# A change to a kernel

A Trainium2 kernel in raw Bass. Each change is traced through the code before it is run; then its result is given, and at the end why.

## The inputs

From the reference program:

~~~python
D_MODEL = 1024
BATCH = 1
SEQ = 512
DEPTH = 1
CTX_LEN = 256
GRID_W = 64
HEAD_DIM = 128
N_Q_HEADS = D_MODEL // HEAD_DIM
N_KV_HEADS = N_Q_HEADS // 4
GQA_GROUP = N_Q_HEADS // N_KV_HEADS
ROPE_AXIS_DIM = HEAD_DIM // 2
ROPE_THETA = 10000.0
Q_BLOCK = 128
CONV_DIM = D_MODEL
CONV_WIDTH = 31
PEER_HEADS = 8
PEER_N_KEYS = 128
PEER_EXPERTS = PEER_N_KEYS * PEER_N_KEYS
PEER_TOPK = 16
PEER_KEY_DIM = 256
PEER_HALF = PEER_KEY_DIM // 2
PEER_CHUNK = 128
N_MOD = 6
EPS = 1e-6
Q_W = N_Q_HEADS * HEAD_DIM
KV_W = N_KV_HEADS * HEAD_DIM
IN_SPLITS = (Q_W, Q_W + KV_W, Q_W + 2 * KV_W, Q_W + 2 * KV_W + 2 * CONV_DIM, Q_W + 2 * KV_W + 2 * CONV_DIM + D_MODEL)
IN_W = IN_SPLITS[-1] + D_MODEL
HEAD_DIM_2 = 64
MOBA_HEADS = D_MODEL // 128
MOBA_WIDTH = MOBA_HEADS * HEAD_DIM_2
DIFF_HEADS = D_MODEL // 256
DIFF_QK_WIDTH = DIFF_HEADS * 2 * HEAD_DIM_2
DIFF_VDIM = 2 * HEAD_DIM_2
DIFF_WIDTH = DIFF_HEADS * DIFF_VDIM
MIX_WIDTH = MOBA_WIDTH + DIFF_WIDTH
MOBA_BLOCK = 256
def setup_inputs(seed=0):
    out = dict(first_inputs(seed))
    for name, value in second_inputs(seed + 1).items():
        if name != "x":
            out[name + "_2"] = value
    return out
def setup_inputs(seed=0):
    import zlib
    import numpy as np
    out = dict(_drawn_inputs(seed))
    spreads = {}
    factors = {'ctx': 4.842,
     'b_mod': 3.986,
     'norm1_g': 3.053,
     'q_norm_g': 8.0,
     'k_norm_g': 8.0,
     'conv_b': 8.0,
     'conv_ln_g': 2.921,
     'conv_ln_b': 8.0,
     'norm_g_2': 4.241,
     'moba_q_norm_2': 8.0,
     'moba_k_norm_2': 8.0,
     'diff_q_norm_2': 7.897,
     'diff_k_norm_2': 8.0,
     'lambda_q1_2': 4.359,
     'lambda_k1_2': 3.419,
     'lambda_q2_2': 3.068,
     'lambda_k2_2': 8.0,
     'diff_subln_2': 24.776}
    for name, (base, spread) in spreads.items():
        noise = np.random.default_rng([zlib.crc32(name.encode()), seed]).standard_normal(out[name].shape)
        drawn = base * np.exp(spread * noise) if base else spread * noise
        out[name] = __import__('jax').numpy.asarray(drawn.astype(out[name].dtype))
    for name, factor in factors.items():
        out[name] = (out[name] * factor).astype(out[name].dtype)
    return out
~~~

## The kernel

This version passes the check below. Parts that the changes do not touch are left out, as marked.

~~~python
from collections import namedtuple
from contextlib import ExitStack
import numpy as np
import concourse.bass as bass
from concourse import mybir
F32 = mybir.dt.float32
F32R = mybir.dt.float32r
U32 = mybir.dt.uint32
ALU = mybir.AluOpType
ACT = mybir.ActivationFunctionType
AX = mybir.AxisListType.X
T = 512
# ... lines 13 to 19 left out
NG = 32
NPARK = 16
NT = 384
# ... lines 23 to 29 left out
for _name, _n in (("bmod", 48), ("n1", 8), ("n2", 8), ("convb", 8), ("lng", 8),
                  ("lnb", 8), ("ng2", 8), ("mqg", 1), ("mkg", 1), ("dqg", 1), ("dkg", 1),
                  ("taps", 31 * 8)):
    VEC[_name] = (_at, _n)
    _at += _n
# ... lines 35 to 37 left out
for _name, _n in (("qg", 128), ("kg", 128), ("subln", 128),
                  ("lq1", 64), ("lk1", 64), ("lq2", 64), ("lk2", 64)):
    ROW[_name] = (_at, _n)
    _at += _n
# ... lines 42 to 50 left out
def stream_plan():
# ... lines 52 to 55 left out
    for i, w in enumerate(("w_ao", "w_co", "w_o", "w_pq")):
# ... lines 57 to 59 left out
    p += [("u", j) for j in range(4 * NPARK)]
    for m in range(NPARK):
        for w, g in (("u", NPARK + m), ("v", m), ("v", NPARK + m)):
# ... lines 63 to 67 left out
CH = {key: n for n, key in enumerate(PLAN)}
RING = {}
for _n, _key in enumerate(PLAN):
    if _key[0] != "w_mod":
        RING[_n] = len(RING)
BY_RING = list(RING)
V_ORDER = [g for m in range(NPARK) for g in (m, NPARK + m)]
GATHERED = [0]
for _m in range(NPARK):
    for _n in range(12):
# ... lines 78 to 83 stand in the diff
        3: [4, 5, 6, 7], 7: [4, 5, 6, 7]}
FILL = {0: [("proj", 4, 0)], 1: [("proj", 4, 1)], 2: [("proj", 4, 2)], 3: [("q2", 4)],
        4: [("proj", 5, 0, 2, 0)], 5: [("proj", 5, 1, 2, 1)], 6: [("proj", 5, 2, 2, 2)], 7: [("norm", 2)],
        8: [("turn", 2, 0), ("turn", 2, 1), ("turn", 2, 2), ("turn", 2, 3), ("q2", 5)],
        9: [("proj", 6, 0, 3, 0)], 10: [("proj", 6, 1, 3, 1)], 11: [("proj", 6, 2, 3, 2)], 12: [("norm", 3)],
        13: [("turn", 3, 0), ("turn", 3, 1), ("turn", 3, 2), ("turn", 3, 3)], 14: [("v2", 6)],
# ... lines 90 to 109 left out
def psum_plan():
    uses, n_full, n_free = {}, [0] * 8, [0] * 8
    def use(tag, b, reads=1, fulls=1):
        need = n_free[b]
        n_full[b] += fulls
        n_free[b] += reads
        uses[tag] = Use(b, n_full[b], need, n_free[b])
# ... lines 117 to 119 left out
        for tb in range(4):
# ... lines 121 to 125 left out
    for n, key in enumerate(EARLY):
# ... lines 127 to 135 left out
    for n, job in enumerate(attention_jobs()):
# ... lines 137 to 153 left out
    for tb in range(4):
        for i in range(2):
            use(("x1", tb, i), 4 + (2 * tb + i) % 4)
    for k in range(8):
        use(("h2", k), k % 4)
# ... lines 159 to 163 left out
    for j in range(4 * NPARK):
        use(("pk", j), 4 + j % 2)
    for tb in range(4):
# ... lines 167 to 170 left out
    for q in range(12):
        for t4 in range(8):
            use(("oh", q, t4), t4 % 4)
    for g in range(NPARK, NG):
        for j in range(4):
            use(("du", g, j), 6 + j % 2)
    for tb in range(3):
# ... lines 178 to 184 stand in the diff
        if g < 2:
            for blk in range(4):
                use(("tu", g, blk), PROJ[g][blk])
    n_ss = 0
    for step in SECOND:
        what, n = step[0], step[1]
# ... lines 191 to 210 left out
    for tb in range(4):
        use(("out", 1, tb), tb)
    return uses
USES = psum_plan()
def ring_plan():
    out, n_chunk = {}, 0
    def inner(n):
        nonlocal n_chunk
        n_chunk += 1
        out[n] = ("chunk", n_chunk)
    def last(key, tag):
        out[CH[key]] = (f"full{USES[tag].bank}", USES[tag].full)
    for n, key in enumerate(PLAN):
# ... lines 224 to 226 left out
        if w in ("w_qkv", "w_in2", "w_out2"):
            if key[2] < 3:
                inner(n)
            elif w == "w_qkv":
                last(key, ("v", 5) if i == 2 else ("q", i, 3))
            else:
                last(key, ("pj" if w == "w_in2" else "out", i, 3))
        elif w == "u":
            last(key, ("pk", i) if i < 4 * NPARK else ("du", i // 4, i % 4))
        elif w == "v":
            if i < 4 * NG - 1:
                inner(n)
            else:
                last(key, ("y2", 2, 1))
        elif w in ("w_ao", "w_co", "w_o"):
            last(key, (w[2:] if w != "w_o" else "wo", i))
        elif w == "w_pq":
            last(key, ("pq", i))
        elif key in EARLY:
            last(key, ("e", EARLY.index(key)))
    for n, job in enumerate(attention_jobs()):
        if job:
            last(job, ("j", n))
    return out
USED = ring_plan()
MODS = {n: i + 1 for i, n in enumerate(n for n, key in enumerate(PLAN) if key[0] == "w_mod")}
LATE = [CH["u", 52 + q] + 3 for q in range(12)]
DENSE = CH["u", 4 * NPARK]
LOW_DVE = set(LATE) | set(range(DENSE, DENSE + 12 * NPARK))
LOW = {}
_n = {"lo": 0, "lov": 0}
for _c in RING:
    _w = "lov" if _c in LOW_DVE else "lo"
    _n[_w] += 1
    LOW[_c] = (_w, _n[_w])
ROOTS = {name: n + 1 for n, name in enumerate(
    ["x", "ctx", "qn0", "qn1", "qn2", "kn", "qn3", "conv", "h20", "h21", "h22", "h23", "r1", "r2",
# ... lines 264 to 266 left out
SIGNALS = (
    "vecs", "ident", "iota", "rows", "cos", "sin", "ctx", "x", "crow", "crow1", "modw0", "modw1", "modw2", "modw3", "modw4", "modw5", "modw6", "modw7",
    "raw0", "raw1", "raw2", "raw3", "pkg0", "pkg1", "pkg2", "sga", "sgc", "x1", "keys", "pk0", "pk1", "pk2",
    "wd0", "wd1", "early_g0", "early_w0", "early_w1",
    "ga0", "ga1", "ga2", "ga3", "ga4", "ga5", "ga6", "wg0", "wg1", "gt0", "fin_g", "mrow", "out",
# ... lines 272 to 278 stand in the diff
    "wexp", "prodh", "pexp2", "sil", "tmh", "lam", "ltv", "sqd",
    "hcg", "hxg", "h2g", "h3g", "cRg", "ohA",
)
def build(nc, a, out):
    ctx = ExitStack()
    with ctx:
# ... lines 285 to 287 left out
        full = [s[f"full{i}"] for i in range(8)]
        free = [ctx.enter_context(nc.semaphore(f"s_free{i}")) for i in range(8)]
        bank = [ctx.enter_context(nc.psum_tensor(f"bank{i}", [128, 512], F32)) for i in range(8)]
        def at(name, kb, shape, dt=F32):
            return nc.alloc_sbuf_tensor_at(name, shape, dt, offset=BASE + int(kb * KB))
        FB = 136
        vecs = at("vecs", 0, [128, NVEC])
        mod = at("mod", 1.5, [128, 48, 2])
        ident = at("ident", 2, [128, 128])
# ... lines 297 to 305 left out
        XA, XB = (XAh, XAl), (XBh, XBl)
# ... lines 307 to 310 left out
        modw = [at(f"modw{i}", o, [128, 1024]) for i, o in enumerate(
# ... lines 312 to 329 left out
        pkg = [at(f"pkg{i}", FB + o, [128, 512]) for i, o in enumerate((58, 60, 34))]
        P1 = [at(f"P1_{i}", FB + o, [128, 768]) for i, o in enumerate((28, 31, 64))]
# ... lines 332 to 335 left out
        lu = [at(f"lu{i}", FB + 60 + 2 * i, [128, 512]) for i in range(4)]
        mu = at("mu", FB + 64, [128, 512])
        rsd = at("rsd", FB, [128, 512])
        x1 = at("x1", FB + 44, [128, 4, 1024])
        h2 = at("h2", FB + 28, [128, 4, 1024])
# ... lines 341 to 347 left out
        g2r = at("g2r", FB + 28, [128, 1024])
# ... lines 349 to 353 left out
        top = at("top", FB + 60, [128, 16, 16])
# ... lines 355 to 361 left out
        pk = [at(f"pk{i}", FB + o, [128, NT]) for i, o in enumerate((34, 42, 68))]
# ... lines 363 to 366 left out
        XGh, XGl = at("XGh", 104, [128, 8, NT], F32R), at("XGl", 116, [128, 8, NT], F32R)
        ohA = at("ohA", FB + 60, [128, NOH, 128])
        ohB = at("ohB", FB + 65.5, [128, NOH, 128])
        ga = [at(f"ga{i}", o, [128, 1024])
              for i, o in enumerate((FB + 60, FB + 64, FB + 32, FB + 36, FB + 40, 128, 132))]
        act0 = at("act0", FB + 71, [128, 128])
        y0 = at("y0", FB + 24, [128, 1024])
        yb = at("yb", FB, [128, 4, 1024])
        fg = at("fg", FB + 16, [128, 1024])
        jk3 = [at("jk3", FB + 20, [128, 1024]), at("jk4", FB + 24, [128, 1024])]
        qk2 = [at(f"qk2_{i}", FB + 8 * i, [128, 4, 512]) for i in range(4)]
        stg = at("stg", FB + 32, [128, 4, 512])
        sq2 = [at(f"sq2_{i}", o, [128, 256]) for i, o in enumerate((FB + 70.5, 135))]
        v2 = [at(f"v2_{i}", 104 + 8 * i, [128, 4, 512]) for i in range(2)]
        mixed = at("mixed", 120, [128, 4, 1024])
        mrow = at("mrow", FB + 60, [128, MROW])
        Pb = [at(f"Pb{i}", o, [128, 512]) for i, o in enumerate((FB + 62, FB + 64, FB + 66, FB + 68, 64, 66, 68, 70))]
        PT2 = [at("PT2_0", FB + 42, [128, 4, 128]), at("PT2_1", FB + 40, [128, 4, 128])]
# ... lines 385 to 390 left out
        ss3 = sml[:, 128:144]
        ss2 = sml[:, 144:176]
        lam = sml[:, 216:224]
        def vec(name, i=0, n=1):
            o = VEC[name][0] + i
            return vecs[:, o:o + n]
# ... lines 397 to 411 left out
        JOB = {n: CH[job] for n, job in enumerate(jobs) if job}
        GATES = [("e", 4 + m) for m in range(5)] + [("j", n) for n, job in enumerate(jobs) if job and job[0] == "w_g"]
        GATE_OF = {n: int(job[1]) for n, job in enumerate(jobs) if job and job[0] == "w_g"}
# ... lines 415 to 417 left out
        for cb in range(8):
            for part, key in enumerate((("w_u", 8 + cb), ("w_u", cb))):
                GLU[cb, part] = ("e", EARLY.index(key)) if cb < 2 else ("j", jobs.index(key))
        def sync_program(e):
# ... lines 422 to 475 left out
            e.dma_start(x1[:, :, :], a["x"].rearrange("(b p) d -> p b d", p=128)).then_inc(s["x1"], 16)
# ... lines 477 to 509 left out
            for m in range(NPARK):
                for j in range(4):
                    loads(CH["u", 4 * (NPARK + m) + j] + 4)
                for p in (2 * m + 2, 2 * m + 3):
                    if p < NG:
                        e.wait_ge(s["prod"], 4 * (p - 1))
                        load_weights(p, 0, 12, f"wg{p % 2}")
                        if p % 2 == 0:
# ... lines 518 to 520 left out
                            e.wait_ge(s["prodl"], 4 * (p - 1))
# ... lines 522 to 525 left out
            e.wait_ge(s["prodl"], 4 * NG)
            e.dma_start(fg[:, :], a["fin_g"].partition_broadcast(128)).then_inc(s["fin_g"], 16)
            e.wait_ge(s["h3v"], 5)
# ... lines 529 to 544 left out
        def tensor_program(e):
            def hold(tag):
                u = USES[tag]
                if u.need:
                    e.wait_ge(free[u.bank], u.need)
                return bank[u.bank], full[u.bank]
            def chunk(key):
                n = CH[key]
                low, count = LOW[n]
                e.wait_ge(s[low], count)
                r = RING[n] % NRING
                return Rh[:, r, :], Rl[:, r, :]
# ... lines 557 to 565 left out
            def gemm_T(key, X, tag, ready=None, t0=0):
                hi, lo = chunk(key)
# ... lines 568 to 574 left out
            def gemm_tok_chunk(key, q, work, X_of, ready=None):
                hi, lo = chunk(key)
                for n, tag in enumerate(work):
# ... lines 578 to 582 left out
                    for kk in range(2):
# ... lines 584 to 587 left out
                        tok = slice(tb * 128, tb * 128 + 128)
# ... lines 589 to 591 left out
                    elif n == len(work) - 1:
                        t.then_inc(s["chunk"], 1)
            def turned(name, src, nb, ready):
                for k in range(8):
                    o, done = hold((name, k))
                    if k == 0:
                        ready()
                    for tb in range(nb):
                        t = e.transpose(o[:, tb * 128:(tb + 1) * 128], src[:, tb, k * 128:(k + 1) * 128], ident[:, :])
                    t.then_inc(done, 1)
            def cs_ready():
                e.wait_ge(s["cs"], 2)
            def xs_ready():
                e.wait_ge(s["ident"], 16)
# ... lines 606 to 685 left out
            o, _ = hold(("var",))
# ... lines 687 to 714 left out
            def h2_ready():
                e.wait_ge(s["h2s"], 4)
# ... lines 717 to 727 left out
            for k in range(8):
# ... lines 729 to 731 left out
                for tb in range(4):
                    t = e.transpose(o[:, tb * 128:(tb + 1) * 128], h2[:, tb, k * 128:(k + 1) * 128], ident[:, :])
# ... lines 734 to 738 left out
            for m in range(16):
                gemm_T(("w_pq", m), XA, ("pq", m), (lambda k: blocks("h2", k)) if m == 0 else None)
                if m == 10:
                    e.wait_ge(s["diag"], 1)
                    for i in range(2):
                        o, done = hold(("g2", i))
# ... lines 745 to 748 left out
            def parked(j):
                hi, lo = chunk(("u", j))
                o, done = hold(("pk", j))
                for k in range(8):
                    c = slice(k * 128, k * 128 + 128)
                    t = mm3(o[:, 0:NT], hi[:, c], lo[:, c], XAh[:, k, 128:T], XAl[:, k, 128:T], k == 0, k == 7)
# ... lines 755 to 758 left out
            def park(j0, n):
                for j in range(j0, j0 + n):
                    for _ in parked(j):
                        pass
            def scores2(tb):
# ... lines 764 to 766 left out
                for q in range(4):
                    o, done = hold(("sc", tb, q))
# ... lines 769 to 773 left out
            def by_pair(tb):
                o, done = hold(("bp", tb))
                e.wait_ge(s["weigh"], tb + 1)
                for j in range(3):
                    t = e.transpose(o[:, j * 128:(j + 1) * 128], sel[:, j, :], ident[:, :])
# ... lines 779 to 788 left out
            for q in range(12):
                steps = parked(52 + q)
                for t4 in range(8):
                    o, done = hold(("oh", q, t4))
                    for r in range(4):
                        tok = 32 * q + 4 * t4 + r
                        slot = tok % NOH
                        if r % 2:
                            e.wait_ge(s["ohA"], tok // 2 + 1)
                        e.wait_ge(s["oh"], tok + 1)
                        t = e.matmul(o[:, r * 128:(r + 1) * 128], ohA[:, slot, :], ohB[:, slot, :], start=True, stop=True)
                    t.then_inc(done, 1)
                    next(steps)
# ... lines 802 to 808 stand in the diff
                    if first:
                        for i in range(2):
                            hold(("y2", tb, i))
                    tok = slice(tb * 128, tb * 128 + 128)
                    for i in range(2):
                        e.matmul(o[i][:, :], XGh[:, x, tok], hi[:, 512 * i:512 * i + 512], start=first, stop=False)
# ... lines 815 to 834 stand in the diff
            def turn2(kind, blk):
                o, done = hold(("tu", kind, blk))
                if blk == 0:
                    e.wait_ge(s["pmix"], kind + 1)
                for tb in range(4):
                    t = e.transpose(o[:, tb * 128:(tb + 1) * 128], stg[:, tb, blk * 128:(blk + 1) * 128], ident[:, :])
# ... lines 841 to 853 left out
            def turned_mixed(k):
                o, done = hold(("tm", k))
                e.wait_ge(s["gated"], 4 if k < 4 else 4 * (k - 2))
                for tb in range(4):
                    t = e.transpose(o[:, tb * 128:(tb + 1) * 128], mixed[:, tb, k * 128:(k + 1) * 128], ident[:, :])
# ... lines 859 to 863 left out
            def out_chunk(g, q):
                gemm_tok_chunk(("w_out2", g, q), q, [("out", g, tb) for tb in range(4)],
                               [(XA, tb) for tb in range(4)], mixed_ready if g == 0 else None)
            n_ss = 0
            for step in SECOND:
# ... lines 869 to 875 left out
                elif what in ("mA", "dA"):
# ... lines 877 to 879 left out
                    for half in range(2):
                        o, done = hold(("ss", n_ss))
# ... lines 882 to 890 left out
                elif what in ("mB", "dB"):
# ... lines 892 to 894 left out
                    o, done = hold(("tp", what[0], n, half))
# ... lines 896 to 899 left out
                    for k in range(qb + 1):
                        t = e.transpose(o[:, k * 128:(k + 1) * 128], P_[:, k * 128:(k + 1) * 128], ident[:, :])
                    t.then_inc(done, 1)
                elif what == "mC":
                    j, qb = n // 4, n % 4
                    o, done = hold(("ap", "m", n))
# ... lines 906 to 936 left out
        def scalar_program(e):
            split = 0
            def ahead(last):
                nonlocal split
                while split <= min(last, len(PLAN) - 1):
# ... lines 942 to 950 left out
                    e.activation(Rh[:, r % NRING, :], raw[:, n % NRAW, :], ACT.Copy).then_inc(s["hi"], 1)
# ... lines 952 to 954 left out
            def high(name, X, off, n, tmp, chunks=None):
                for k in range(8):
                    if chunks and k - 1 in chunks:
                        ahead(chunks[k - 1])
                    if name == "hx" and k == 3:
                        square_sums("ctx", cs, 4, 2, crow[:, 1, :])
                    u = USES[name, k]
                    e.wait_ge(free[u.bank], u.done)
                    e.activation(X[0][:, k, off:off + n], tmp[k % 4][:, 0:n], ACT.Copy).then_inc(s[name + "h"], 1)
            e.dma_start(ident[:, :], a["ident"]).then_inc(s["ident"], 16)
# ... lines 965 to 1085 left out
            def normed1(n):
                ks = sml[:, 104 + 8 * (n % 3):112 + 8 * (n % 3)]
                e.wait_ge(s["pinv"], n + 1)
                e.activation(P1[n % 3][:, :], P1[n % 3][:, :], ACT.Copy, scale=ks[:, 7:8]).then_inc(s["pnorm"], 1)
# ... lines 1090 to 1141 left out
            for b in range(4):
                u = USES["x1", b, 1]
                e.wait_ge(free[u.bank], u.done)
                if b:
                    e.wait_ge(s["sqd"], b)
                e.activation(jk2[:, :], x1[:, b, :], ACT.Square, accum_out=sml[:, 128 + 2 * b:129 + 2 * b]
                             ).then_inc(s["sqd"], 1)
                root(f"h2{b}", sml[:, 129 + 2 * b:130 + 2 * b])
            high("h2", XA, 0, 512, lu)
            def by_token(name, i, dst):
                u = USES[name, i]
                e.wait_ge(full[u.bank], u.full)
                e.activation(dst[:, 512 * i:512 * i + 512], bank[u.bank][:, :], ACT.Copy).then_inc(free[u.bank], 1)
# ... lines 1155 to 1173 left out
            def scores2(tb):
                if tb:
                    e.wait_ge(s["top"], tb)
# ... lines 1177 to 1199 left out
            for q in range(12):
                w = wb[q % 2]
                for t4 in range(8):
                    u = USES["oh", q, t4]
# ... lines 1204 to 1212 left out
                for t4 in range(4, 8):
                    e.wait_ge(free[t4 % 4], USES["oh", q, t4].done)
                e.dma_start(wd[q], w[:, :, :]).then_inc(s[f"wd{q % 2}"], 16)
            def weighed(p, j):
# ... lines 1217 to 1219 left out
                elif p >= 2:
                    read, count = USED[CH["v", 4 * V_ORDER[p - 2] + j]]
                    e.wait_ge(s[read], count)
                e.wait_ge(s["prod"], 4 * p + j + 1)
                e.activation(XGh[:, 4 * (p % 2) + j, :], gt[p % 2][:, j, :], ACT.Copy).then_inc(s["prodh"], 1)
            for m in range(NPARK):
                for j in range(4):
                    g = NPARK + m
                    ahead(CH["u", 4 * g + j] + 3)
                    if m == NPARK // 2 and j == 0:
# ... lines 1230 to 1235 left out
                    if m and j == 0:
                        e.wait_ge(s["prodl"], 8 * m)
# ... lines 1238 to 1241 left out
                        for i in range(4):
                            weighed(0, i)
                    if m == 0 or j == 0:
                        weighed(2 * m + 1, j if m == 0 else 3)
                for j in range(4):
# ... lines 1247 to 1271 stand in the diff
                if kind == 0 and blk == 0:
                    e.wait_ge(s["xn"], 4)
                gain = vec(("mqg", "mkg", "dqg", "dkg")[kind])
                e.activation(qk2[kind][:, blk, :], bank[u.bank][:, :], ACT.Copy, scale=gain).then_inc(free[u.bank], 1)
            project(0, 3)
# ... lines 1277 to 1299 left out
            for step in SECOND:
# ... lines 1301 to 1318 left out
                elif what in ("mA", "dA"):
                    nk = (n % 4 + 1) * 128
                    for half in range(2):
                        stt = sml[:, 224 + 4 * (n_ss % 8):228 + 4 * (n_ss % 8)]
                        e.wait_ge(s["neg2"], n_ss + 1)
                        e.activation(Pb[n_ss % 8][:, 0:nk], Pb[n_ss % 8][:, 0:nk], ACT.Exp, bias=stt[:, 1:2], scale=SC2,
# ... lines 1325 to 1341 left out
                elif what == "dC":
# ... lines 1343 to 1348 left out
                    if n:
                        e.wait_ge(s["sqd"], 12 + n)
                    e.activation(sjunk[:, :], bank[u.bank][:, 0:128], ACT.Square, scale=rc,
                                 accum_out=sml[:, 80 + n:81 + n]).then_inc(s["sqd"], 1)
                    e.activation(o, bank[u.bank][:, 0:128], ACT.Copy, scale=rc).then_inc(free[u.bank], 1)
# ... lines 1354 to 1365 left out
        def gpsimd_program(e):
            made = 0
            def lows(last):
                nonlocal made
                while made <= min(last, len(PLAN) - 1):
# ... lines 1371 to 1375 left out
                    e.wait_ge(s["hi"], r + 1)
                    e.tensor_tensor(Rl[:, r % NRING, :], raw[:, n % NRAW, :], Rh[:, r % NRING, :].bitcast(F32),
                                    ALU.subtract).then_inc(s["lo"], 1)
# ... lines 1379 to 1408 left out
            gathered = 0
# ... lines 1410 to 1424 left out
            e.wait_ge(s["oh"], NT)
# ... lines 1426 to 1436 left out
        def vector_program(e):
            n_own = 0
            def own(ins):
                nonlocal n_own
                n_own += 1
                ins.then_inc(s["dve"], 1)
                return n_own
            def after(count):
                e.wait_ge(s["dve"], count)
            def variance(name, dst, src, n):
                e.tensor_scalar(dst, src, 1.0 / n, EPS, ALU.mult, ALU.add).then_inc(s["var"], 1)
# ... lines 1448 to 1454 left out
            def into_T(name, X, off, n, scl, sft, tmp, first=None):
                def low(k):
                    if k in LOW_V:
                        e.wait_ge(s[name + "h"], k + 1)
                        e.tensor_tensor(X[1][:, k, off:off + n], tmp[k % 4][:, 0:n],
                                        X[0][:, k, off:off + n].bitcast(F32), ALU.subtract).then_inc(s[name + "v"], 1)
                for k in range(8):
                    if first:
                        first(k)
                    u = USES[name, k]
                    e.wait_ge(full[u.bank], u.full)
                    if k >= 4:
                        e.wait_ge(s[name + "h"], k - 3)
                        if k - 4 in LOW_G:
                            e.wait_ge(s[name + "g"], LOW_G.index(k - 4) + 1)
                        else:
                            e.wait_ge(s[name + "v"], LOW_V.index(k - 4) + 1)
                        if name == "h2" and k < 7:
                            e.wait_ge(s["xtb"], k - 3)
                        elif name == "h2":
                            y = USES["xt", 0]
                            e.wait_ge(full[y.bank], y.full)
                    if sft is None:
                        t = e.tensor_scalar(tmp[k % 4][:, 0:n], bank[u.bank][:, 0:n], scl[:, k:k + 1], None, ALU.mult)
                    else:
                        t = e.tensor_scalar(tmp[k % 4][:, 0:n], bank[u.bank][:, 0:n], scl[:, k:k + 1], sft[:, k:k + 1],
                                            ALU.mult, ALU.add)
                    t.then_inc(free[u.bank], 1)
                    if k >= 2:
                        low(k - 2)
                low(6)
                low(7)
# ... lines 1487 to 1726 left out
            for cb in range(8):
# ... lines 1728 to 1733 left out
                e.tensor_tensor(sgc[:, cb, :], sgc[:, cb, :], sga[:, cb, :], ALU.add).then_inc(s["mg"], 1)
# ... lines 1735 to 1749 left out
            def add_T(name):
                for tb in range(4):
                    for i in range(2):
# ... lines 1753 to 1755 left out
                        e.tensor_tensor(v, v, bank[u.bank][:, :], ALU.add).then_inc(free[u.bank], 1)
            e.wait_ge(s["x1"], 16)
            add_T("x1")
            for b in range(4):
                o = 128 + 2 * b
                e.wait_ge(s["sqd"], b + 1)
                variance(f"h2{b}", sml[:, o + 1:o + 2], sml[:, o:o + 1], D)
                after(invert(f"h2{b}", sml[:, o + 1:o + 2]))
                e.tensor_scalar(h2[:, b, :], x1[:, b, :], sml[:, o + 1:o + 2], None, ALU.mult).then_inc(s["h2s"], 1)
# ... lines 1765 to 1770 left out
            e.wait_ge(s["ident"], 16)
# ... lines 1772 to 1778 left out
            def best16(a_, b_, last=None):
# ... lines 1780 to 1793 left out
                for i, r in enumerate(both):
                    after(t3[i])
                    ins = e.max_index(r[3][:, 8:16], r[2][:, 8:16], r[1])
                    if i and last:
                        ins.then_inc(last, 1)
# ... lines 1799 to 1801 left out
            def topk_keys(tb):
                for m in range(0, 16, 2):
# ... lines 1804 to 1806 left out
                    best16(*[(sco[:, i, :], wk[i % 2][:, 0:128], top[:, i, :], tix[:, i, :]) for i in (m, m + 1)],
                           last=s["top"] if m == 14 else None)
            def topk_pairs(tb):
                e.wait_ge(s["top"], tb + 1)
# ... lines 1811 to 1839 left out
            def weigh(tb, t):
# ... lines 1841 to 1847 left out
                e.tensor_tensor(sw, sw, zs.unsqueeze(2).broadcast_to([128, 8, 16]), ALU.mult).then_inc(s["weigh"], 1)
            y = USES["xt", 1]
            e.wait_ge(full[y.bank], y.full)
            for tb in range(4):
                topk_keys(tb)
                weigh(tb, topk_pairs(tb))
                if tb == 0:
                    e.wait_ge(s["weigh"], 1)
# ... lines 1856 to 1863 left out
            for q in range(12):
                for t4 in range(8):
                    if t4 == 5:
                        c = LATE[q]
                        r = RING[c]
                        e.wait_ge(s["hi"], r + 1)
                        e.tensor_tensor(Rl[:, r % NRING, :], raw[:, c % NRAW, :], Rh[:, r % NRING, :].bitcast(F32),
                                        ALU.subtract).then_inc(s["lov"], 1)
                    for r in range(4):
                        tok = 32 * q + 4 * t4 + r
                        slot = tok % NOH
                        if tok >= NOH:
                            y = USES["oh", (tok - NOH) // 32, (tok - NOH) % 32 // 4]
                            e.wait_ge(full[y.bank], y.full)
                        if r % 2 == 0:
                            own(e.tensor_scalar(ohA[:, slot, :], iota[:, :], idx3[:, 0, tok:tok + 1], None, ALU.is_equal))
                        e.tensor_scalar(ohB[:, slot, :], iota[:, :], idx3[:, 1, tok:tok + 1], idx3[:, 2, tok:tok + 1],
                                        ALU.is_equal, ALU.mult).then_inc(s["oh"], 1)
            def product(p, j):
# ... lines 1883 to 1891 left out
                else:
                    u = USES["du", V_ORDER[p], j]
                    e.wait_ge(free[u.bank], u.done)
                e.tensor_tensor(vq, vq, wg[i][:, :, 32 * j:32 * j + 32], ALU.mult).then_inc(s["prod"], 1)
            def product_low(p, j):
                i = p % 2
                e.wait_ge(s["prodh"], 4 * p + j + 1)
                e.tensor_tensor(XGl[:, 4 * i + j, :], gt[i][:, j, :], XGh[:, 4 * i + j, :].bitcast(F32), ALU.subtract
                                ).then_inc(s["prodl"], 1)
            def low_half(n):
                c = DENSE + n
                r = RING[c]
                if n < 12 * NPARK and c not in LATE:
                    e.wait_ge(s["hi"], r + 1)
                    e.tensor_tensor(Rl[:, r % NRING, :], raw[:, c % NRAW, :], Rh[:, r % NRING, :].bitcast(F32),
                                    ALU.subtract).then_inc(s["lov"], 1)
            taken = 0
            def gathered(upto):
                nonlocal taken
                while taken < upto:
                    n = taken
                    taken += 1
                    v = ga[n % NGB][:, :]
                    if n == 0:
                        for i in range(2):
                            u = USES["xt", i]
                            e.wait_ge(free[u.bank], u.done)
                    if n == 128:
                        e.wait_ge(s["actg"], 1)
                        after(t_w0)
                        after(own(e.tensor_tensor(act0[:, :], act0[:, :], w0[:, :], ALU.mult)))
                    e.wait_ge(s[f"ga{n % NGB}"], 16 * (n // NGB + 1))
                    if n < 128:
                        t = e.tensor_tensor_reduce(out=v, in0=v, in1=x0[:, :], scale=1.0, scalar=0.0, op0=ALU.mult,
                                                   op1=ALU.add, accum_out=act0[:, n:n + 1])
                    else:
                        e.wait_ge(s["sp"], n)
                        j = n - 128
                        if j == 0:
                            t = e.tensor_scalar(y0[:, :], v, act0[:, 0:1], None, ALU.mult)
                        else:
                            t = e.scalar_tensor_tensor(out=y0[:, :], in0=v, scalar=act0[:, j:j + 1], in1=y0[:, :],
                                                       op0=ALU.mult, op1=ALU.add)
# ... lines 1935 to 1941 stand in the diff
                        now = (2 * m + 1, n - 1)
                    else:
# ... lines 1944 to 1950 stand in the diff
                    if m == 0 and n == 3:
                        for j in range(4):
                            product(0, j)
                        for j in range(4):
                            product_low(0, j)
            e.wait_ge(s["sp"], 256)
# ... lines 1957 to 1979 stand in the diff
            after(invert("r1", r1))
            t = own(e.tensor_tensor(ss3[:, 8:12], r1, r1, ALU.mult))
            after(t)
            t = own(e.tensor_tensor(r2, r2, ss3[:, 8:12], ALU.mult))
# ... lines 1984 to 1995 stand in the diff
            def squares2(kind, tbs):
                nonlocal n_sq
                for tb in tbs:
                    u = USES["pj", (0, 1, 4, 5)[kind], tb]
                    for hf in range(2):
# ... lines 2001 to 2006 left out
                        t = own(e.tensor_reduce(ss2[:, o:o + 4], w[:, :].rearrange("p (h d) -> p h d", d=64), AX, ALU.add))
# ... lines 2008 to 2032 left out
            for n, (p, q) in enumerate((("lq1", "lk1"), ("lq2", "lk2"))):
                t = own(e.tensor_tensor(lj[:, 64 * n:64 * n + 64], row(p), row(q), ALU.mult))
                after(t)
                e.tensor_reduce(lam[:, n:n + 1], lj[:, 64 * n:64 * n + 64], AX, ALU.add).then_inc(s["lamin"], 1)
# ... lines 2037 to 2040 left out
            t_lam = own(e.tensor_scalar(lam[:, 5:6], lam[:, 4:5], -LAM0, None, ALU.add))
# ... lines 2042 to 2072 left out
            for step in SECOND:
# ... lines 2074 to 2117 left out
                elif what == "dB":
# ... lines 2119 to 2129 left out
                    e.scalar_tensor_tensor(out=Pb[i][:, 0:nk], in0=Pb[i + 1][:, 0:nk], scalar=st2[:, 1, 3:4],
                                           in1=Pb[i][:, 0:nk], op0=ALU.mult, op1=ALU.add).then_inc(s["mixd"], 1)
                elif what == "dD":
                    if n in (0, 3):
                        name, st3 = ("sub2", sml[:, 80:92]) if n == 0 else ("sub3", sml[:, 92:96])
                        e.wait_ge(s["sqd"], 24 if n == 0 else 28)
# ... lines 2136 to 2149 left out
            e.wait_ge(s["xn"], 4)
# ... lines 2151 to 2158 left out
        def _(e):
            sync_program(e)
        @block.vector
        def _(e):
            vector_program(e)
        @block.scalar
        def _(e):
            scalar_program(e)
        @block.gpsimd
        def _(e):
            gpsimd_program(e)
        @block.tensor
        def _(e):
            tensor_program(e)
def kernel(**inp):
# ... lines 2174 to 2183 left out
    vec = {"bmod": colv(f["b_mod"]), "n1": colv(f["norm1_g"]),
# ... lines 2185 to 2187 left out
    for n, w in (("mqg", "moba_q_norm_2"), ("mkg", "moba_k_norm_2"), ("dqg", "diff_q_norm_2"),
                 ("dkg", "diff_k_norm_2")):
        vec[n] = np.tile(f[w].reshape(64, 1), (2, 1))
    rowd = {"qg": "q_norm_g", "kg": "k_norm_g", "subln": "diff_subln_2", "lq1": "lambda_q1_2",
            "lk1": "lambda_k1_2", "lq2": "lambda_q2_2", "lk2": "lambda_k2_2"}
    tok = np.arange(T)
# ... lines 2194 to 2234 left out
~~~

## The check

Each version is built for the chip and then run in the instruction-level simulator with its race detector on. The run must end, and the outputs must be finite and agree with the reference within bounds. A version can fail by a data race, a semaphore race, a deadlock, NaN or inf, wrong values, a read of memory that it has not written, or a refusal by the build. The simulator fills memory that was never written with NaN and refuses most reads of bytes that still belong to an earlier tile.

## Change 1, to the kernel above

~~~diff
--- before.py
+++ after.py
@@ -78,6 +78,10 @@
         _k = 2 if 4 <= _n < 8 else 1
         if _m == NPARK // 2 and _n < 4:
             _k = (0, 1, 1, 2)[_n]
+        if _m in (2, 4, 10, 12) and _n == 2:
+            _k = 2
+        if _m == NPARK - 1 and _n >= 8:
+            _k = 0
         GATHERED.append(GATHERED[-1] + _k)
 Use = namedtuple("Use", "bank full need done")
 PROJ = {0: [0, 1, 2, 3], 1: [4, 5, 6, 7], 2: [0, 1, 2, 3], 4: [4, 5, 6, 7], 5: [4, 5, 6, 7], 6: [4, 5, 6, 7],
@@ -178,7 +182,7 @@
         for i in range(2):
             use(("y2", tb, i), 2 * tb + i)
     for k in range(8):
-        use(("h3", k), k % 4)
+        use(("h3", k), (6, 7, 0, 1)[k % 4])
     for g in range(3):
         for tb in range(4):
             use(("pj", g, tb), PROJ[g][tb])
@@ -272,7 +276,7 @@
     "hi", "lo", "lov", "chunk", "wmod",
     "var", "std",
     "dve", "ones", "cs", "xs", "neg", "pinv", "m1b", "m1c", "kn", "qn", "conv", "sub", "cn", "mg", "mRl", "cRv",
-    "hcv", "hxv", "h2v", "h3v", "h2s", "top", "weigh", "oh", "prod", "prodl", "h3s", "yb", "xn",
+    "hcv", "hxv", "h2v", "h3v", "h2s", "top", "weigh", "oh", "prod", "prodl", "r12", "yb", "xn",
     "neg2", "diag", "eid", "sp", "x2", "pmix", "mixd", "gated", "expin", "lamin",
     "xtb",
     "actg", "pnorm", "sc", "ssq", "kst", "sq", "gb", "pexp", "sgas", "sgcs", "sqc", "cRh", "mRh", "hch", "hxh", "h2h", "h3h",
@@ -802,7 +806,7 @@
             def second(p, j):
                 hi, lo = chunk(("v", 4 * V_ORDER[p] + j))
                 e.wait_ge(s["prodl"], 4 * p + j + 1)
-                first, last = p == 0 and j == 0, p == NG - 1 and j == 3
+                first = p == 0 and j == 0
                 x = 4 * (p % 2) + j
                 for tb in range(3):
                     o = [bank[2 * tb], bank[2 * tb + 1]]
@@ -815,20 +819,45 @@
                     for i in range(2):
                         e.matmul(o[i][:, :], XGh[:, x, tok], lo[:, 512 * i:512 * i + 512], start=False, stop=False)
                     for i in range(2):
-                        t = e.matmul(o[i][:, :], XGl[:, x, tok], hi[:, 512 * i:512 * i + 512], start=False, stop=last)
-                        if last:
-                            t.then_inc(full[2 * tb + i], 1)
-                if not last:
-                    t.then_inc(s["chunk"], 1)
+                        t = e.matmul(o[i][:, :], XGl[:, x, tok], hi[:, 512 * i:512 * i + 512], start=False, stop=False)
+                t.then_inc(s["chunk"], 1)
             for m in range(NPARK):
                 for j in range(4):
                     gemm_T(("u", 4 * (NPARK + m) + j), XA, ("du", NPARK + m, j), t0=128)
                 for p in (2 * m, 2 * m + 1):
-                    for j in range(4):
-                        second(p, j)
-            def h3_ready():
-                e.wait_ge(s["h3s"], 4)
-            turned("h3", h2, 4, h3_ready)
+                    if p < NG - 1:
+                        for j in range(4):
+                            second(p, j)
+            for tb in range(3):
+                tok = slice(tb * 128, tb * 128 + 128)
+                for j in range(4):
+                    hi, lo = chunk(("v", 4 * V_ORDER[NG - 1] + j))
+                    e.wait_ge(s["prodl"], 4 * (NG - 1) + j + 1)
+                    x, last = 4 * ((NG - 1) % 2) + j, j == 3
+                    for i in range(2):
+                        o, c = bank[2 * tb + i], slice(512 * i, 512 * i + 512)
+                        e.matmul(o[:, :], XGh[:, x, tok], hi[:, c], start=False, stop=False)
+                        e.matmul(o[:, :], XGh[:, x, tok], lo[:, c], start=False, stop=False)
+                        t = e.matmul(o[:, :], XGl[:, x, tok], hi[:, c], start=False, stop=last)
+                        if last:
+                            t.then_inc(full[2 * tb + i], 1)
+                    if tb == 2 and not last:
+                        t.then_inc(s["chunk"], 1)
+            for k in range(4):
+                o, _ = hold(("h3", k))
+                for n, tb in enumerate((1, 2, 0)):
+                    if k == 0:
+                        e.wait_ge(s["yb"], n + 1)
+                    e.transpose(o[:, tb * 128:(tb + 1) * 128], yb[:, tb, k * 128:(k + 1) * 128], ident[:, :])
+            e.wait_ge(s["yb"], 4)
+            for k in range(8):
+                if k < 4:
+                    o, done = bank[USES["h3", k].bank], full[USES["h3", k].bank]
+                else:
+                    o, done = hold(("h3", k))
+                for tb in ((3,) if k < 4 else range(4)):
+                    t = e.transpose(o[:, tb * 128:(tb + 1) * 128], yb[:, tb, k * 128:(k + 1) * 128], ident[:, :])
+                t.then_inc(done, 1)
             def project(g, q):
                 gemm_tok_chunk(("w_in2", g, q), q, [("pj", g, tb) for tb in range(4)], [(XA, tb) for tb in range(4)],
                                (lambda n, k: blocks("h3", k) if n == 0 else None) if g == 0 else None)
@@ -1247,25 +1276,31 @@
                     ahead(CH["v", 4 * (NPARK + m) + j] + 3)
                     if m < NPARK - 1:
                         weighed(2 * m + 2, j)
-            for b in range(4):
-                e.wait_ge(s["x2"], b + 1)
+            def squares3(n):
+                b = (1, 2, 0, 3)[n]
+                e.wait_ge(s["x2"], n + 1)
                 for i, v in enumerate((x1, yb)):
                     if i:
-                        e.wait_ge(s["yb"], b + 1)
-                    if b:
-                        e.wait_ge(s["sqd"], 4 + 2 * b - 1 + i)
+                        e.wait_ge(s["yb"], n + 1)
+                    if n:
+                        e.wait_ge(s["sqd"], 4 + 2 * n - 1 + i)
                     e.activation(jk3[i][:, :], v[:, b, :], ACT.Square, accum_out=ss3[:, 4 * i + b:4 * i + b + 1]
                                  ).then_inc(s["sqd"], 1)
+            for n in range(3):
+                squares3(n)
+            high("h3", XA, 0, 512, lu)
+            squares3(3)
             root("r1", ss3[:, 0:4])
             root("r2", ss3[:, 4:8])
-            high("h3", XA, 0, 512, lu)
             def project(g, q):
                 ahead(CH["w_in2", g, q] + 3)
             def evict2(g, dst, func=ACT.Copy):
+                e.wait_ge(s["r12"], 1)
                 for tb in range(4):
                     u = USES["pj", g, tb]
                     e.wait_ge(full[u.bank], u.full)
-                    e.activation(dst[:, tb, :], bank[u.bank][:, :], func).then_inc(free[u.bank], 1)
+                    e.activation(dst[:, tb, :], bank[u.bank][:, :], func, scale=ss3[:, 4 + tb:5 + tb]
+                                 ).then_inc(free[u.bank], 1)
             def turn2(kind, blk):
                 u = USES["tu", kind, blk]
                 e.wait_ge(full[u.bank], u.full)
@@ -1935,7 +1970,9 @@
                     t.then_inc(s["sp"], 1)
             for m in range(NPARK):
                 for n in range(12):
-                    low_half(12 * m + n + 2)
+                    if m == NPARK - 1 and n in (7, 8):
+                        low_half(12 * m + 2 * n - 5)
+                    low_half(12 * m + (n + 2 if m < NPARK - 1 or n < 7 else 2 * n - 4))
                     if m == 0 and n < 8:
                         now = (1, n - 4) if n >= 4 else None
                     elif 1 <= n <= 4:
@@ -1944,7 +1981,7 @@
                         now = (2 * m + 2, n - 8) if n >= 8 and m < NPARK - 1 else None
                     if now:
                         product(*now)
-                    gathered(GATHERED[12 * m + n] + 1)
+                    gathered(min(GATHERED[12 * m + n] + 1, 256))
                     if now:
                         product_low(*now)
                     gathered(GATHERED[12 * m + n + 1])
@@ -1957,23 +1994,23 @@
             for i in range(2):
                 u = USES["g2", i]
                 e.wait_ge(free[u.bank], u.done)
-            t = own(e.tensor_tensor(yb[:, 0, :], y0[:, :], g2r[:, :], ALU.mult))
-            after(t)
-            e.tensor_tensor(x1[:, 0, :], x1[:, 0, :], yb[:, 0, :], ALU.add).then_inc(s["x2"], 1)
-            for tb in range(3):
-                for i in range(2):
-                    u = USES["y2", tb, i]
-                    h = slice(512 * i, 512 * i + 512)
-                    e.wait_ge(full[u.bank], u.full)
-                    e.tensor_tensor(yb[:, tb + 1, h], bank[u.bank][:, :], g2r[:, h], ALU.mult).then_inc(free[u.bank], 1)
-                for i in range(2):
-                    u = USES["y2", tb, i]
-                    e.wait_ge(free[u.bank], u.done)
-                e.tensor_tensor(x1[:, tb + 1, :], x1[:, tb + 1, :], yb[:, tb + 1, :], ALU.add).then_inc(s["x2"], 1)
             e.wait_ge(s["fin_g"], 16)
-            for b in range(4):
-                e.wait_ge(s["x2"], b + 1)
+            for n, b in enumerate((1, 2, 0, 3)):
+                if b:
+                    for i in range(2):
+                        u = USES["y2", b - 1, i]
+                        h = slice(512 * i, 512 * i + 512)
+                        e.wait_ge(full[u.bank], u.full)
+                        e.tensor_tensor(yb[:, b, h], bank[u.bank][:, :], g2r[:, h], ALU.mult).then_inc(free[u.bank], 1)
+                    for i in range(2):
+                        u = USES["y2", b - 1, i]
+                        e.wait_ge(free[u.bank], u.done)
+                else:
+                    after(own(e.tensor_tensor(yb[:, 0, :], y0[:, :], g2r[:, :], ALU.mult)))
+                e.tensor_tensor(x1[:, b, :], x1[:, b, :], yb[:, b, :], ALU.add).then_inc(s["x2"], 1)
+                e.wait_ge(s["x2"], n + 1)
                 e.tensor_tensor(yb[:, b, :], x1[:, b, :], fg[:, :], ALU.mult).then_inc(s["yb"], 1)
+            into_T("h3", XA, 0, 512, vec("ng2", 0, 8), None, lu)
             r1, r2 = ss3[:, 0:4], ss3[:, 4:8]
             e.wait_ge(s["sqd"], 12)
             variance("r1", r1, r1, D)
@@ -1984,12 +2021,8 @@
             after(t)
             variance("r2", r2, r2, D)
             after(invert("r2", r2))
-            t = own(e.tensor_tensor(r2, r2, r1, ALU.mult))
-            after(t)
+            e.tensor_tensor(r2, r2, r1, ALU.mult).then_inc(s["r12"], 1)
             e.wait_ge(s["yb"], 4)
-            for b in range(4):
-                e.tensor_scalar(h2[:, b, :], yb[:, b, :], r2[:, b:b + 1], None, ALU.mult).then_inc(s["h3s"], 1)
-            into_T("h3", XA, 0, 512, vec("ng2", 0, 8), None, lu)
             for b in range(4):
                 e.tensor_scalar(x1[:, b, :], yb[:, b, :], r1[:, b:b + 1], None, ALU.mult).then_inc(s["xn"], 1)
             n_sq = 0
~~~

### Trace

**Step 1. Hunks in order.**
- GATHERED: `_k = 2` at n=2 for m in (2, 4, 10, 12); `_k = 0` for m=15, n>=8.
- `psum_plan`: h3 moves from banks 0-3 to `(6, 7, 0, 1)[k % 4]`.
- SIGNALS: `h3s` goes, `r12` comes.
- `second`: always increments `chunk`, never stops a group.
- Tensor tail: p=31 runs with tb outermost; the h3 transposes read `yb`, for k<4 with tb in order 1, 2, 0, then 3.
- Scalar: `squares3(n)` in order b = 1, 2, 0, 3; `high("h3")` moves before `squares3(3)`; `evict2` waits `r12` and scales by `ss3[:, 4+tb]`.
- Vector: `low_half` indices change for m=15; `gathered` gets a cap of 256.
- Vector tail: one loop over b = 1, 2, 0, 3 writing `yb`, `x1`, `x2`; `into_T("h3")` is earlier and `h2` is no longer written.

**Step 2. Do the gather counts still total 256?** A normal m gives 8·1 + 4·2 = 16; m=8 has 0+1+1+2 = 4 for n<4, also 16. Four rows gain one, and m=15 loses four: 256. For m=15, n=8, GATHERED[188] = 256, and `min(GATHERED[12 * m + n] + 1, 256)` stops an index of 257. Balanced.

**Step 3. Does `low_half` still make every chunk once, in order?** For m=15, n=0..6 gives 182..188. n=7 gives 180+14-5 = 189, then 190. n=8 gives 191, then 192, which `n < 12 * NPARK` discards; n=9..11 give 194 and above, discarded. The sequence matches LOW's order. 191 waits for `hi`, made by scalar's `ahead(CH["v", 124] + 3)`, before which scalar needs `weighed(31, 3)`, so prod 128. Vector issues `product(31, 3)` at m=15, n=4, ahead of n=8. No cycle there.

**Step 4. Does the tb-outer tail hold too many ring slots?** It needs v chunks 124-127 resident until tb=2. NRING is left out. In the passing oh loop, vector at t4=5 waits for `hi` of chunk u(52+q)+3, while tensor finishes reading u(52+q) only at t4=7, after one-hots vector writes later. If a slot's `hi` waits for the release of its previous chunk (the lines of `ahead` are left out, but USED exists for this), three slots would hang, so there are at least four. With four, chunk 127 needs v(15,3), released by `second(30, 3)`. That is ordered earlier, so the tail is satisfied. Scalar may stall on the w_in2 chunks until tb=2, but `weighed(31, 3)` has already been issued.

**Step 5. Chunk and full counts.** `ring_plan` gives `chunk` to every v but index 127. The code makes 31·4 increments in `second`, plus 3 from `if tb == 2 and not last`, the same total in the same order. Index 127 is released by full5 of `("y2", 2, 1)`, from the very last matmul. TensorE matmuls complete in program order by the Trainium skill's TensorE page, so earlier reads are done. Each y2 bank gets one full, at j=3.

**Step 6. h3 in banks 6, 7, 0, 1.** k=0 and k=1 hold for the last du reads, k=2 and k=3 for the reads of `y2(0, 0)` and `y2(0, 1)`, which vector makes at its first trip. k<4 skips `hold` on the second visit, but `full` has not been raised, so nobody evicts between. k=4 (bank 6) holds for the read of k=0. One full per k. Tensor waits yb 1, 2, 3 before tb 1, 2, 0, matching vector's order, then `e.wait_ge(s["yb"], 4)`. Vector's trips need only y2 fulls already issued. No deadlock shows.

**Step 7. Vector tail on one engine.** Trip n=0, b=1: both halves of `yb[:, 1, h]` increment `free`; vector waits for both; the `x1` addition increments `x2` to 1; vector waits `x2 >= 1`; `yb[:, 1, :]` is rewritten and `yb` becomes 1. Trip n=1, b=2 is alike. Trip n=2, b=0 takes the else arm:
`after(own(e.tensor_tensor(yb[:, 0, :], y0[:, :], g2r[:, :], ALU.mult)))`.
So `y0` is first consumed here, after `yb` has reached 2. The Trainium skill's VectorE page gives a semaphore as one cure for a stale same-engine read after write, and each such pair here has one.

**Step 8. Does anyone write `y0`'s bytes before that read?** The addresses:
`y0 = at("y0", FB + 24, [128, 1024])` covers FB+24 to FB+28 KiB.
`jk3 = [at("jk3", FB + 20, ...), at("jk4", FB + 24, ...)]`, so `jk3[1]` covers FB+24 to FB+28 KiB. These are exactly the same bytes.
Scalar writes `jk3[i]` as the Square output in `squares3`. Trip n=0, b=1: waits `x2 >= 1`, writes `jk3[0]`; at i=1 waits `yb >= 1`, then writes 4 KiB per partition into `jk3[1]`. There is no `sqd` wait at n=0. `yb >= 1` is met by the increment for b=1, two trips before vector reads `y0`.

**Step 9. Is there another order between them?** Vector's read of `y0` at n=2 is preceded by waits on `full` of banks 2, 3, on `free` and on `x2`, none of which scalar's square raises. Scalar's write follows only vector's first trip. At n=1 scalar writes `jk3[1]` again after `yb >= 2`, still no proof of the `y0` read. In the old code trip b=0 came first in vector, and `yb` rose only after all four `x2`; so `yb >= 1` implied `y0` had been read. The reordering to (1, 2, 0, 3) removed that implication. The write and the read are unordered: a data race, and one that can replace the expert sum for block 0 by squares of `yb`.

**Step 10. Remaining places.** `ss3` counts: sqd 4+8 = 12, matching `e.wait_ge(s["sqd"], 12)`. `lu` at FB+60..68 overlaps `ga0` and `ga1`, whose consumption `e.wait_ge(s["sp"], 256)` closes. `evict2`'s scale is a [128, 1] fp32 operand, legal for ACTIVATE, and `r12` follows its write. Whether the sums in `squares2` take scaled or unscaled values lies in lines left out, and does not decide anything here.

**Step 11. Weighing.** Counts, banks and ring use hold up. The `jk4`/`y0` overlap is unordered on every schedule, and the race detector meets it before any output is compared. Wrong values for block 0 would be the second symptom. The forecast is a failure by a data race between scalar's Square into `jk3[1]` and vector's read of `y0`.

Verdict before the run: it fails with a data race (chance of passing: 3 in 100).

### Result

The version deadlocked.

~~~text
DeadlockException: Deadlock detected!
simulate(): machine quiescent with 6 timeline(s) still parked — deadlock:
  Core 0: DVE waits for ACT, ACT waits for DVE.
  Core 0: DVE is stuck at I-5676 (EventSemaphore, just before kernel.py:1957): s_actg (Sem197) is 0 and must be >= 1. ACT I-9802 (Activation, kernel.py:1260) would add 1, but comes 3 instructions after I-9797, where ACT is stuck.
  Core 0: ACT is stuck at I-9797 (Activation, kernel.py:1253): s_prod (Sem181) is 67 and must be >= 68. DVE I-5688 (TensorTensor, kernel.py:1930) would add 1, but comes 7 instructions after I-5676, where DVE is stuck; 60 more instructions would add to it.
  Core 0: PE is stuck at I-20812 (EventSemaphore, just before kernel.py:562): s_lov (Sem152) is 106 and must be >= 107. DVE I-5685 (TensorTensor, kernel.py:1941) would add 1, but comes 5 instructions after I-5676, where DVE is stuck; 94 more instructions would add to it.
  Core 0: SP is stuck at I-1026 (DMACopy, kernel.py:437): s_lov (Sem152) is 106 and must be >= 107. DVE I-5685 (TensorTensor, kernel.py:1941) would add 1, but comes 5 instructions after I-5676, where DVE is stuck; 94 more instructions would add to it.
  Core 0: PL is stuck at I-12196 (RegisterMove, just before kernel.py:1453): s_sp (Sem189) is 128 and must be >= 129. DVE I-5681 (TensorScalarPtr, kernel.py:1966) would add 1, but comes 3 instructions after I-5676, where DVE is stuck; 127 more instructions would add to it.
~~~

## Trying a fix

DVE waits for `actg` 1, which ACT I-9802 would give. ACT is held earlier at I-9797 by `prod` 68, that is `weighed(16, 3)`, whose `product(16, 3)` DVE issues at m=7, n=11. The two extra gathers of m=2 and 4 raise GATHERED[94] from 126 to 128, so at m=7, n=10 `gathered(GATHERED[12 * m + n] + 1)` asks for 129 and enters `if n == 128:` with `prod` at 67. PE, SP and PL wait on DVE. A repair must keep GATHERED[96] at 128 and still place four extra gathers before n=8 of m=15. All four therefore go to m above 8; delaying the wait alone would leave the order wrong. The `jk4` write over unread `y0`, found in steps 8 and 9, is mended too: the `y0` product is finished before the loop raises `yb`.

~~~diff
--- before.py
+++ after.py
@@ -79,5 +79,5 @@
         if _m == NPARK // 2 and _n < 4:
             _k = (0, 1, 1, 2)[_n]
-        if _m in (2, 4, 10, 12) and _n == 2:
+        if _m in (9, 10, 12, 13) and _n == 2:
             _k = 2
         if _m == NPARK - 1 and _n >= 8:
@@ -1996,4 +1996,5 @@
                 e.wait_ge(free[u.bank], u.done)
             e.wait_ge(s["fin_g"], 16)
+            after(own(e.tensor_tensor(yb[:, 0, :], y0[:, :], g2r[:, :], ALU.mult)))
             for n, b in enumerate((1, 2, 0, 3)):
                 if b:
@@ -2006,6 +2007,4 @@
                         u = USES["y2", b - 1, i]
                         e.wait_ge(free[u.bank], u.done)
-                else:
-                    after(own(e.tensor_tensor(yb[:, 0, :], y0[:, :], g2r[:, :], ALU.mult)))
                 e.tensor_tensor(x1[:, b, :], x1[:, b, :], yb[:, b, :], ALU.add).then_inc(s["x2"], 1)
                 e.wait_ge(s["x2"], n + 1)
~~~

GATHERED[96] returns to 128, so the first 129 is asked at m=8, n=0, as in the passing kernel, after `product(16, 3)`. Four extras still bring GATHERED[188] to 256. The early `y0` product completes before any `yb` increment, so every `jk4` write follows that read. The remaining risk is what the deadlock hid: the scaling in `evict2` against left-out lines of `squares2`, the unprinted ring size, and memory reused by the earlier h3 tail. A pass is more likely than not. Chance of passing: 72 in 100.

The patched version passed the check.

The run confirms that the patched program ends with right values; the patched version was not run on a chip. Both changes cure, but neither was tested alone, and no run showed the `y0` race. Gathers move from m=2 and 4 to 9 and 13, and the `y0` product leaves the third trip. "must keep GATHERED[96] at 128" is too strong: by the printed lines this cycle is avoided if `GATHERED[94]` stays at most 127 and `GATHERED[95]` at most 128, because `product(16, 3)` is issued at m=7, n=11 before the gathers of that step. No such table was run, and the waits inside scalar's `ahead` are left out. Moving `jk4` to bytes that nothing else uses at that time would also end the `y0` race.

## Why change 1 failed

The rule comes from the code: a wait must not precede, in its own queue, an instruction its setter needs. Before the change each ordinary m took 16 gathers, so m = 8 started at exactly 128, and the held-back `(0, 1, 1, 2)[_n]` kept the count there for its first step. Gather 128 thus came after every product that ACT takes before it raises `actg`. The cycle is in the program, so a chip would hang too (not run).

The trace in hindsight. Step 2 went wrong. It added the quotas to 256 and wrote "Balanced", checking only the total and the cap. It never asked where the running sum crosses 128, although the code prints `if n == 128:` with `e.wait_ge(s["actg"], 1)`, the older table holds back `(0, 1, 1, 2)[_n]` at m = 8, and scalar has `if m == NPARK // 2 and j == 0:`. The body of that last block is left out, but its place after `weighed(16, 3)` was visible.

Step 11 is false in "Counts, banks and ring use hold up" and in ranking the race first: the run stops in the dense loop, long before the tail. The race of steps 8 and 9 follows from the printed lines, but the failing run never reached it. The patched version does not have it, since the read of `y0` completes before `yb` first rises.

To carry over. When a change shifts a per-step quota table, check the running sum at each index where the consumer waits on another engine, not only the total, and compare that place with what the setter still needs from the same queue.
